# A change to a kernel

A Trainium2 kernel in raw Bass. Each change is traced through the code before it is run; then its result is given, and at the end why.

## The inputs

From the reference program:

~~~python
D_MODEL = 1024
BATCH = 1
SEQ = 256
DEPTH = 4
CTX_LEN = 256
GRID_W = 64
N_MIXERS = 3
EPS = 1e-6
NA_HEADS = 16
NA_HEAD_DIM = D_MODEL // NA_HEADS
NA_KH = 8
NA_KW = 16
NA_SCALE = NA_HEAD_DIM ** -0.5
RET_HEADS = 4
RET_QK_DIM = D_MODEL // RET_HEADS
RET_V_DIM = 2 * D_MODEL // RET_HEADS
RET_CHUNK = 128
ROPE_BASE = 10000.0
CONV_WIDTH = 31
FFN_HIDDEN = 2816
FFN_CONV_WIDTH = 3
N_NA_LAYERS = (DEPTH + 2) // 3
N_RET_LAYERS = (DEPTH + 1) // 3
N_CONV_LAYERS = DEPTH // 3
kernel_name = 'hybrid_na_retnet_conformer_dit'
F32 = jnp.float32
_drawn_inputs = setup_inputs
def setup_inputs(seed: int = 0) -> dict:
    key = jax.random.key(seed)
    ks = iter(jax.random.split(key, 48))
    D = D_MODEL
    def nrm(shape, scale):
        return jax.random.normal(next(ks), shape, F32) * scale
    base_logit = jnp.log(jnp.power(2.0, 5.0 + jnp.arange(RET_HEADS, dtype=F32)) - 1.0)
    return {
        'x': nrm((BATCH, SEQ, D), 1.0),
        'c': nrm((BATCH, D), 1.0),
        'ctx': nrm((BATCH, CTX_LEN, D), 1.0),
        'c_ctx': nrm((D,), 1.0),
        'ada_w': nrm((DEPTH, D, 6 * D), D ** -0.5),
        'ada_b': nrm((DEPTH, 6 * D), 0.02),
        'norm_mix': 1.0 + nrm((DEPTH, D), 0.1),
        'norm_ffn': 1.0 + nrm((DEPTH, D), 0.1),
        'na_w_qkv': nrm((N_NA_LAYERS, D, 3 * D), D ** -0.5),
        'na_w_o': nrm((N_NA_LAYERS, D, D), D ** -0.5),
        'na_q_gain': 1.0 + nrm((N_NA_LAYERS, NA_HEAD_DIM), 0.1),
        'na_k_gain': 1.0 + nrm((N_NA_LAYERS, NA_HEAD_DIM), 0.1),
        'na_rpb': nrm((N_NA_LAYERS, NA_HEADS, 2 * NA_KH - 1, 2 * NA_KW - 1), 0.1),
        'ret_w_q': nrm((N_RET_LAYERS, D, RET_HEADS * RET_QK_DIM), D ** -0.5),
        'ret_w_k': nrm((N_RET_LAYERS, D, RET_HEADS * RET_QK_DIM), D ** -0.5),
        'ret_w_v': nrm((N_RET_LAYERS, D, RET_HEADS * RET_V_DIM), D ** -0.5),
        'ret_w_g': nrm((N_RET_LAYERS, D, RET_HEADS * RET_V_DIM), D ** -0.5),
        'ret_w_o': nrm((N_RET_LAYERS, RET_HEADS * RET_V_DIM, D), (RET_HEADS * RET_V_DIM) ** -0.5),
        'ret_gn_gain': 1.0 + nrm((N_RET_LAYERS, RET_HEADS * RET_V_DIM), 0.1),
        'ret_decay_logit': base_logit + nrm((N_RET_LAYERS, 2, RET_HEADS), 0.1),
        'cv_w_pw1': nrm((N_CONV_LAYERS, D, 2 * D), D ** -0.5),
        'cv_b_pw1': nrm((N_CONV_LAYERS, 2 * D), 0.02),
        'cv_w_dw': nrm((N_CONV_LAYERS, CONV_WIDTH, D), CONV_WIDTH ** -0.5),
        'cv_b_dw': nrm((N_CONV_LAYERS, D), 0.02),
        'cv_ln_g': 1.0 + nrm((N_CONV_LAYERS, D), 0.1),
        'cv_ln_b': nrm((N_CONV_LAYERS, D), 0.02),
        'cv_w_pw2': nrm((N_CONV_LAYERS, D, D), D ** -0.5),
        'cv_b_pw2': nrm((N_CONV_LAYERS, D), 0.02),
        'ffn_w_up': nrm((DEPTH, D, 2 * FFN_HIDDEN), D ** -0.5),
        'ffn_w_dw': nrm((DEPTH, FFN_CONV_WIDTH, FFN_HIDDEN), FFN_CONV_WIDTH ** -0.5),
        'ffn_b_dw': nrm((DEPTH, FFN_HIDDEN), 0.02),
        'ffn_w_down': nrm((DEPTH, FFN_HIDDEN, D), FFN_HIDDEN ** -0.5),
    }
def setup_inputs(seed=0):
    import zlib
    import numpy as np
    out = dict(_drawn_inputs(seed))
    spreads = {}
    factors = {'na_q_gain': 4.091,
     'na_k_gain': 4.361,
     'na_rpb': 8.0,
     'cv_b_pw1': 8.0,
     'cv_b_dw': 8.0,
     'cv_ln_b': 8.0,
     'cv_b_pw2': 6.909,
     'ffn_b_dw': 3.375}
    for name, (base, spread) in spreads.items():
        noise = np.random.default_rng([zlib.crc32(name.encode()), seed]).standard_normal(out[name].shape)
        drawn = base * np.exp(spread * noise) if base else spread * noise
        out[name] = __import__('jax').numpy.asarray(drawn.astype(out[name].dtype))
    for name, factor in factors.items():
        out[name] = (out[name] * factor).astype(out[name].dtype)
    return out
~~~

## The kernel

This version passes the check below. Parts that the changes do not touch are left out, as marked.

~~~python
from contextlib import ExitStack
import numpy as np
import concourse.bass as bass
from concourse import mybir
F32 = mybir.dt.float32
F32R = mybir.dt.float32r
ALU = mybir.AluOpType
ACT = mybir.ActivationFunctionType
AX = mybir.AxisListType.X
P = 128
D = 1024
C = D // P
CTX = 256
SEQ = 256
T = CTX + SEQ
TB = T // P
# ... lines 17 to 19 left out
ALL = slice(0, T)
# ... lines 21 to 36 left out
FFN_H = 2816
FC = FFN_H // P
DOWN = (8, 8, 6)
SLOTS = 4
# ... lines 41 to 46 stand in the diff
        self.first, self.per, self.i = first, per, i
        self.slot = first % SLOTS
        self.n = first + per * i
        self.lap = first // SLOTS + (per // SLOTS) * i
    def ahead(self, k):
        return Step(self.first + k, self.per, self.i)
def plan():
    group, tile, ready = 0, 0, 0
    layers = []
    for layer in range(DEPTH):
        p = {"mix": group, "mix_tile": tile, "mix_ready": ready}
# ... lines 58 to 84 left out
        p["up_tile"] = tile
# ... lines 86 to 89 left out
    return layers, group
def bodies(engine, count, unroll=False):
    if unroll:
        yield from range(count)
# ... lines 94 to 99 stand in the diff
    ctx = ExitStack()
    with ctx:
        def sb(name, shape, dt=F32):
            return ctx.enter_context(nc.sbuf_tensor(name, shape, dt))
        def sem(name):
            return ctx.enter_context(nc.semaphore(name))
        X = sb("X", [P, C, T])
        Hhi = sb("Hhi", [P, C, T], F32R)
        Hlo = sb("Hlo", [P, C, T], F32R)
        Whi = sb("Whi", [P, SLOTS, GROUP], F32R)
        with nc.sbuf_tensor("raw", [P, SLOTS, GROUP], F32) as raw:
            pass
        Wlo = sb("Wlo", [P, SLOTS, GROUP], F32R)
        hb = sb("hb", [P, 2, T])
# ... lines 114 to 119 stand in the diff
        scale = sb("scale", [P, 2, C, 2])
        cfull = sb("cfull", [P, C, 2])
# ... lines 122 to 135 left out
        one = sb("one", [P, P])
# ... lines 137 to 146 left out
        def region(*tensors):
            with ExitStack() as stack:
                return [stack.enter_context(nc.sbuf_tensor(n, s, dt)) for n, s, dt in tensors]
        ada_raw, = region(("ada_raw", [P, 16, GROUP], F32))
        Ghi, Glo, cv = region(("Ghi", [P, FC, T], F32R), ("Glo", [P, FC, T], F32R), ("cv", [P, 2, T], F32))
# ... lines 152 to 166 left out
        U, odd, pooled, prods, Wc, glu_s, zeros = region(
            ("U", [P, 2, T], F32), ("odd", [P, 2, T], F32), ("pooled", [P, 2, T], F32), ("prods", [P, 4, T], F32),
            ("Wc", [P, C, T], F32), ("glu_s", [P, 2, T], F32), ("zeros", [P, T], F32))
        bank = [ctx.enter_context(nc.psum_tensor(f"bank{b}", [P, 512], F32)) for b in range(8)]
# ... lines 171 to 173 left out
        x_loaded = sem("x_loaded")
        hi_split = sem("hi_split")
        lo_split = sem("lo_split")
        weights_used = sem("weights_used")
        tile_free = sem("tile_free")
# ... lines 179 to 181 left out
        ada_rows_made = sem("ada_rows_made")
        rows_copied = sem("rows_copied")
# ... lines 184 to 189 stand in the diff
        norm_scaled = sem("norm_scaled")
        h_hi = sem("h_hi")
        h_ready = sem("h_ready")
# ... lines 193 to 228 left out
        tap_done = sem("tap_done")
        tap_made = sem("tap_made")
        tap_cleared = sem("tap_cleared")
# ... lines 232 to 245 left out
        FREE0 = 4
        SCORED0 = 8
        mid = CONV_W // 2
# ... lines 249 to 257 stand in the diff
                  (rope, cos_sin), (decay, logit), (gn_gain, gn), (cv_bias, cvb), (cv_filter, cvf),
                  (ffn_filter, fff), (ones, one), (head_ones, one_head), (identity, ident), (pick, picker)]
# ... lines 260 to 262 left out
        def _(sp):
# ... lines 264 to 268 left out
            with sp.Fori(1, n_groups // SLOTS) as lap:
                for s in range(SLOTS):
                    sp.wait_ge(weights_used, SLOTS * lap + (s - SLOTS + 1))
                    sp.dma_start(raw[:, s, :], weights[SLOTS * lap + s, :, :]).then_inc(raw_loaded[s], 16)
            last = layers[-1]
            sp.wait_ge(tile_free, FREE0 + last["down_tile"] + C)
            sp.dma_start(out, X[:, :, XT]).then_inc(out_stored, 16)
            sp.wait_ge(out_stored, 16)
        @block.gpsimd
        def _(pool):
            g = nc.gpsimd
            def clear_total(r, tok):
                if r:
# ... lines 282 to 288 stand in the diff
                g.tensor_tensor(total[:, tok], total[:, tok], square[:, c_static % 2, tok], ALU.add)\
# ... lines 290 to 299 stand in the diff
                pool.wait_ge(norm_summed, r + 1)
                for par in range(2):
                    for a in range(6):
                        src = bass.AP(rpb.tensor, j * NA_HEADS * RPB_H * RPB_W + (a + 5 - par) * RPB_W - 48,
                                      [[1, GRID_W], [RPB_H * RPB_W, NA_HEADS], [1, GRID_W]])
                        dst = rel_in[:, :, :].rearrange("p (h a) k -> p h a k", a=6)
                        g.dma_start(dst[64 * par:64 * par + 64, :, a, :], src).then_inc(rel_loaded, 16)
# ... lines 307 to 312 left out
                pool.wait_ge(tile_free, FREE0 + layers[layer]["mix_tile"] + 24)
# ... lines 314 to 316 left out
                for i in bodies(pool, C):
                    for par in range(2):
                        pool.wait_ge(scored, SCORED0 + u0 - n_units + n_units // 2 * (par + 1) + n_units * i)
                        half = slice(64 * par, 64 * par + 64)
                        g.tensor_copy(Qz[half, par, tok], QK[half, i, tok]).then_inc(q_staged, 1)
                pool.wait_ge(q_staged, 2 * C * (j + 1))
# ... lines 323 to 329 stand in the diff
                if layer % 3 == 0:
                    pairs_staged(layer)
                    out_tile = p["mix_tile"] + 24
                elif layer % 3 == 1:
                    def add(dst, a0, b0):
                        return g.tensor_tensor(dst, decay_t[:, 0, a0:a0 + CTX], decay_t[:, 1, b0:b0 + CTX], ALU.add)
                    for h in range(RET_HEADS):
# ... lines 337 to 348 left out
                        add(A[2][:, 0:CTX], P, 3 * P).then_inc(mask_made, 1)
                        add(A[2][:, CTX:T], 0, 2 * P).then_inc(mask_made, 1)
                    out_tile = p["mix_tile"] + 48
                else:
                    g.memset(zeros[:, :], 0.0).then_inc(tap_cleared, 1)
                    pool.wait_ge(tap_cleared, 1)
                    for i in bodies(pool, 4):
                        for k in range(2):
# ... lines 357 to 369 left out
                    out_tile = p["mix_tile"] + 16
# ... lines 371 to 374 left out
        def _(pe):
            t = nc.tensor
            def three(dst, st, w, hi, lo, start, stop):
                t.matmul(dst, Whi[:, st.slot, w], hi, start=start, stop=False)
                t.matmul(dst, Whi[:, st.slot, w], lo, start=False, stop=False)
                return t.matmul(dst, Wlo[:, st.slot, w], hi, start=False, stop=stop)
            def three_moving(dst, st, w, hi, lo, start, stop):
                t.matmul(dst, hi, Whi[:, st.slot, w], start=start, stop=False)
                t.matmul(dst, lo, Whi[:, st.slot, w], start=False, stop=False)
                return t.matmul(dst, hi, Wlo[:, st.slot, w], start=False, stop=stop)
            def tile(index, static, groups, hi, lo, tok, ready=None):
                pe.wait_ge(tile_free, index + 1)
                dst, k, count = bank[static % 4], 0, sum(n for _, n in groups)
                for st, n in groups:
                    pe.wait_ge(lo_split, st.n + 1)
                    for q in range(n):
                        if ready:
                            pe.wait_ge(ready[0], ready[1] + k + 1)
                        last = three(dst[:, tok], st, slice(P * q, P * q + P), hi[:, k, tok], lo[:, k, tok],
# ... lines 394 to 407 stand in the diff
                    pe.wait_ge(raw_loaded[st.slot], 16 * (st.lap + 1))
                    for q in range(2):
                        k = 2 * quarter + q
                        last = t.matmul(bank[b][0:2, :], csilu[:, k, :], raw[:, st.slot, 512 * q:512 * q + 512],
                                        start=k == 0, stop=k == C - 1)
                    last.then_inc(weights_used, 1)
            def ada_cols(index, n_rows=4):
                pe.wait_ge(rows_copied, index + 1)
                for q in range(4):
                    last = t.matmul(bank[7][:, 2 * q:2 * q + 2], rows[0:n_rows, P * q:P * q + P],
# ... lines 418 to 445 stand in the diff
                per = p["qk_per"]
                qk0 = 2 * C * j
                a0 = 4
                def head_sum(k_static, k, tok):
# ... lines 450 to 472 stand in the diff
                units = [(par, b) for par in range(2) for b in blocks]
                pe.wait_ge(tile_free, FREE0 + p["mix_tile"] + 24)
# ... lines 475 to 521 left out
                for c in range(C):
                    if c >= 4:
                        pe.wait_ge(h_ready, p["o_ready"] + c - 3)
# ... lines 525 to 529 left out
                pe.wait_ge(h_ready, p["o_ready"] + C)
                for i in bodies(pe, 2):
                    for m in range(4):
                        st = Step(p["o"] + per // 4 * m, per, i)
                        if layer == 0:
                            for q in range(2):
                                ada(st.ahead(q), 2 * (m % 2) + q)
                            st = st.ahead(2)
                        tile(p["mix_tile"] + 24 + m + 4 * i, m, [(st, C)], Hhi, Hlo, tok)
# ... lines 539 to 549 stand in the diff
                    if h:
                        pe.wait_ge(weighted, 3 * h)
                    for kb in range(TB):
                        dst = bank[kb][:, :] if kb < 2 else bank[2][:, CTX * (kb - 2):CTX * (kb - 1)]
# ... lines 554 to 557 left out
                def mix_values(h):
                    pe.wait_ge(weighted, 3 * h + 3)
                    for b in range(TB):
                        if h:
                            pe.wait_ge(gn_done, TB * (h - 1) + b + 1)
# ... lines 563 to 574 left out
                pe.wait_ge(gn_done, TB * RET_HEADS)
# ... lines 576 to 584 left out
                        tile(p["mix_tile"] + 32 + m + 4 * i, m, [(Step(p["g"] + m, 4, i), C)], Hhi, Hlo, ALL)
                pe.wait_ge(tile_free, FREE0 + p["mix_tile"] + 48)
                for i in bodies(pe, 2):
                    for m in range(4):
                        tile(p["mix_tile"] + 48 + m + 4 * i, m,
# ... lines 590 to 601 stand in the diff
                ada_cols(index + C, 2)
                ada_cols(index + C + 1, 2)
                for c in range(C):
                    pe.wait_ge(tap_done, TAP_FREE + TAP_STEPS * (c + 1))
                    last = t.matmul(bank[4][:, :], one[:, :], Wc[:, c, :], start=c == 0, stop=c == C - 1)
                last.then_inc(ln_stat, 1)
                for c in range(C):
# ... lines 609 to 618 stand in the diff
                per = p["up_per"]
                r = 2 * layer + 1
                if last_layer:
# ... lines 622 to 635 stand in the diff
                for i in bodies(pe, 2, last_layer):
                    for m in range(4):
# ... lines 638 to 668 left out
        def _(act):
# ... lines 670 to 672 left out
                a.activation(Whi[:, st.slot, :], raw[:, st.slot, :], ACT.Copy).then_inc(hi_split, 1)
            def split(st):
# ... lines 675 to 683 stand in the diff
                if gap is not None:
                    act.wait_ge(weights_used, gap + 4)
# ... lines 686 to 695 left out
            def na(layer, p):
# ... lines 697 to 702 left out
                    a.activation(na_root[:, k_static % 4, tok], bank[4 + k_static % 2][:, tok], ACT.Sqrt,
                                 bias=eps[:, :], scale=1.0 / NA_HD).then_inc(qk_root, 1)
# ... lines 705 to 720 stand in the diff
                for i in bodies(act, 2):
                    for quarter in range(4):
                        split(Step(p["v"] + quarter, 4, i))
# ... lines 724 to 756 left out
                for c in range(C):
                    act.wait_ge(o_turned, C * j + c + 1)
                    a.activation(Hhi[:, c, tok], bank[c % 4][:, tok], ACT.Copy).then_inc(h_hi, 1)
# ... lines 760 to 763 left out
            def retention(p):
# ... lines 765 to 777 left out
                for h in range(RET_HEADS):
                    if h + 1 < RET_HEADS:
                        decays(h + 1)
                    act.wait_ge(gn_stat, 2 * TB * (h + 1))
# ... lines 782 to 786 left out
                for i in bodies(act, 4):
                    for m in range(4):
                        st = Step(p["g"] + m, 4, i)
                        act.wait_ge(weights_used, st.n + 1)
# ... lines 791 to 806 left out
                        act.wait_ge(tile_free, FREE0 + p["mix_tile"] + 2 * k + 1 + 4 * i)
# ... lines 808 to 857 left out
                        act.wait_ge(tile_free, FREE0 + p["up_tile"] + m + 1 + 4 * i)
# ... lines 859 to 907 left out
        def _(dve):
            v = nc.vector
            def split_group(st):
                dve.wait_ge(hi_split, st.n + 1)
                v.tensor_tensor(Wlo[:, st.slot, :], raw[:, st.slot, :], Whi[:, st.slot, :].bitcast(F32), ALU.subtract)\
                    .then_inc(lo_split, 1)
            def split(st):
                st = st.ahead(LEAD)
                if not isinstance(st.n, int) or st.n < n_groups:
                    split_group(st)
            def ada_rows(st, b=6, n_rows=4):
                dve.wait_ge(weights_used, st.n + 1)
                v.tensor_copy(rows[0:n_rows, :], bank[b][0:n_rows, :]).then_inc(rows_copied, 1)
            def ada_store(index, layer, s):
                dve.wait_ge(cols_made, index + 1)
# ... lines 923 to 926 left out
            def norm_apply(layer, part, between={}):
                tok = norm_tokens(layer, part)
                r = 2 * layer + part
                if layer == 0:
                    dve.wait_ge(mod_ready, 12 if part else 4)
# ... lines 932 to 937 left out
                v.reciprocal(rstd[:, tok], root[:, tok]).then_inc(norm_rstd, 1)
                dve.wait_ge(norm_rstd, r + 1)
                ready = layers[layer]["ffn_ready" if part else "mix_ready"]
                def low(c):
                    dve.wait_ge(h_hi, ready + c + 1)
# ... lines 943 to 946 left out
                    last.then_inc(h_ready, 1)
                for c in range(C):
                    if c >= 2:
                        dve.wait_ge(h_ready, ready + c - 1)
# ... lines 951 to 959 left out
            def residual(layer, part, src, m, tok, bias=None):
# ... lines 961 to 963 left out
                last.then_inc(tile_free, 1)
            def projected(layer, first, stride, per, tok, unroll=False):
                part = 1 if stride == 3 else 0
                for i in bodies(dve, 2, unroll):
                    for m in range(4):
                        st = Step(first + stride * m, per, i)
                        for q in range(stride - 1):
                            split(st.ahead(q))
                        dve.wait_ge(weights_used, st.ahead(stride - 1).n + 1)
# ... lines 973 to 986 stand in the diff
                per = p["qk_per"]
                qk0 = 2 * C * j
                for part, tok in ((0, XT if last_layer else ALL), (1, ALL)):
                    def normed(m, k, tok):
                        dve.wait_ge(qk_root, qk0 + k + 1)
                        v.reciprocal(na_root[:, m, tok], na_root[:, m, tok]).then_inc(qk_rstd, 1)
                        dve.wait_ge(qk_rstd, qk0 + k + 1)
# ... lines 994 to 1009 stand in the diff
                            s = 4 + 2 * part + i
                            ada_store(s, 0, s)
                        normed(3, 8 * part + 3 + 4 * i, tok)
# ... lines 1013 to 1051 left out
                for c in range(C):
                    dve.wait_ge(h_hi, p["o_ready"] + c + 1)
                    v.tensor_tensor(Hlo[:, c, tok], bank[c % 4][:, tok], Hhi[:, c, tok].bitcast(F32), ALU.subtract)\
                        .then_inc(h_ready, 1)
                if layer:
                    projected(layer, p["o"], 1, 4, tok)
                else:
                    for i in bodies(dve, 2):
                        for m in range(4):
# ... lines 1061 to 1065 left out
                            dve.wait_ge(weights_used, st.ahead(2).n + 1)
# ... lines 1067 to 1071 left out
            def retention(p):
                cos, sin = cos_sin[:, 0, :], cos_sin[:, 1, :]
                for i in bodies(dve, 4):
                    for k in range(2):
                        split(Step(p["mix"] + 2 * k, 4, i))
                        st = Step(p["mix"] + 2 * k + 1, 4, i)
                        dve.wait_ge(weights_used, st.n + 1)
# ... lines 1079 to 1083 left out
                        v.tensor_copy(QKr[:, j, CT], first[:, CT]).then_inc(tile_free, 1)
                        v.tensor_tensor(rope_t[:, 2, :], second[:, XT], sin, ALU.mult)
                        v.tensor_tensor(rope_t[:, 3, :], second[:, XT], cos, ALU.mult)
                        v.tensor_copy(QKr[:, j + 1, CT], second[:, CT]).then_inc(tile_free, 1)
                        dve.wait_ge(tile_free, FREE0 + p["mix_tile"] + 2 * k + 2 + 4 * i)
# ... lines 1089 to 1123 left out
            def conv(p):
# ... lines 1125 to 1127 left out
                index = ADA_SLICES * 3 + 1
                def chunk(i, k, last):
# ... lines 1130 to 1134 left out
                        dve.wait_ge(tile_free, FREE0 + p["mix_tile"] + 2 * k + 1 + 4 * i)
                        dve.sem_inc(tile_free, 1)
                        ada_store(index + c, 3, 2 + c)
                        dve.sem_inc(lo_split, 8 if last else 4)
# ... lines 1139 to 1182 left out
                v.reciprocal(rstd[:, :], root[:, :]).then_inc(ln_mean, 1)
                dve.wait_ge(ln_mean, 3)
                def low(c):
                    dve.wait_ge(h_hi, p["o_ready"] + c + 1)
                    v.tensor_tensor(Hlo[:, c, :], hb[:, c % 2, :], Hhi[:, c, :].bitcast(F32), ALU.subtract)\
                        .then_inc(h_ready, 1)
                for c in range(C):
                    if c >= 2:
                        dve.wait_ge(h_ready, p["o_ready"] + c - 1)
# ... lines 1192 to 1195 left out
                for i in bodies(dve, 2):
                    for m in range(4):
                        st = Step(p["o"] + m, 4, i)
                        c = m + 4 * i
                        dve.wait_ge(weights_used, st.n + 1)
                        dve.wait_ge(tile_free, FREE0 + p["mix_tile"] + 16 + c - 1)
# ... lines 1202 to 1206 left out
            def ffn(layer, p):
# ... lines 1208 to 1211 left out
                for i in bodies(dve, FC // 2):
                    for m in range(4):
# ... lines 1214 to 1225 stand in the diff
                            f = fff[:, layer, bass.ds(j, 1), :]
                            dve.wait_ge(g_ready, FC * layer + k + 1 + 2 * i)
                            v.tensor_scalar(c3, u3, f[:, 0, 1:2], f[:, 0, 3:4], ALU.mult, ALU.add).then_inc(ffn_tap, 1)
                            dve.wait_ge(ffn_tap, 2 * FC * layer + 2 * k + 1 + 4 * i)
                            v.scalar_tensor_tensor(c3[:, :, 1:], u3[:, :, :-1], f[:, 0, 0:1], c3[:, :, 1:],
                                                   ALU.mult, ALU.add).then_inc(ffn_tap, 1)
                            dve.wait_ge(ffn_tap, 2 * FC * layer + 2 * k + 2 + 4 * i)
                            v.scalar_tensor_tensor(c3[:, :, :-1], u3[:, :, 1:], f[:, 0, 2:3], c3[:, :, :-1],
                                                   ALU.mult, ALU.add).then_inc(tile_free, 1)
                            split(st)
                        else:
                            dve.wait_ge(gelu_done, FC * layer + k + 1 + 2 * i)
                            v.tensor_tensor(cv[:, k, tok], cv[:, k, tok], bank[m][:, tok], ALU.mult)\
                                .then_inc(tile_free, 1)
                            split(st)
                            dve.wait_ge(g_hi, FC * layer + k + 1 + 2 * i)
# ... lines 1242 to 1246 left out
            dve.sem_inc(tile_free, FREE0)
# ... lines 1248 to 1268 left out
            for layer, p in enumerate(layers):
                if layer % 3 == 2:
                    first = p["first_ada"]
                    split_group(Step(first + 3))
                    norm_apply(layer, 0, {
                        0: lambda: dve.sem_inc(lo_split, 4),
# ... lines 1275 to 1293 left out
def _tile_groups(w, order=None):
    k, n = w.shape[0] // P, w.shape[1] // P
    tiles = w.reshape(k, P, n, P).transpose(2, 1, 0, 3)
    return tiles[order] if order is not None else tiles
def _whole(w, order=None):
    return _tile_groups(w, order).reshape(-1, P, GROUP)
# ... lines 1300 to 1305 stand in the diff
    for layer in range(DEPTH):
        j = layer // 3
        if layer % 3 == 0:
            qkv = a["na_w_qkv"][j]
# ... lines 1310 to 1317 stand in the diff
            o = a["ret_w_o"][j].reshape(2, D, D)
            o = np.stack([_whole(o[0]), _whole(o[1])], axis=1).reshape(-1, P, GROUP)
            parts += [_whole(a["ret_w_q"][j]), _whole(a["ret_w_k"][j]),
                      _slices(a["ret_w_v"][j]).reshape(-1, P, GROUP), _whole(a["ret_w_g"][j]), o]
        else:
            pw = _whole(a["cv_w_pw1"][j]).reshape(2, C, P, GROUP).transpose(1, 0, 2, 3)
            pw = np.concatenate([ada[layer + 1][2:2 + C], pw], axis=1)
            parts += [ada[layer + 1][1], pw.reshape(-1, P, GROUP),
                      ada[layer + 1][2 + C:].reshape(-1, P, GROUP), _whole(a["cv_w_pw2"][j])]
        up = _whole(a["ffn_w_up"][layer]).reshape(2, FC, P, GROUP).transpose(1, 0, 2, 3).reshape(-1, P, GROUP)
# ... lines 1328 to 1335 stand in the diff
        parts.append(down.reshape(C, P, 3, GROUP).transpose(0, 2, 1, 3).reshape(-1, P, GROUP))
    return np.concatenate(parts)
# ... lines 1338 to 1340 left out
def _constants():
# ... lines 1342 to 1352 left out
    ahead, back = u - P - p, p + 3 * P - u
    dist = np.stack([np.where(ahead >= 0, ahead, FAR), np.where(back >= 0, back, FAR)], axis=1).astype(np.float32)
    head = np.arange(P) // NA_HD
    return {
# ... lines 1357 to 1360 left out
        "pick": np.tile(np.eye(2, dtype=np.float32), (2, 1)),
    }
def kernel(**inputs):
# ... lines 1364 to 1367 left out
    arrays = {
# ... lines 1369 to 1374 left out
        "na_gain": np.tile(np.stack([a["na_q_gain"], a["na_k_gain"]], axis=1), (1, 1, 2)).transpose(2, 0, 1),
# ... lines 1376 to 1394 left out
~~~

## The check

Each version is built for the chip and then run in the instruction-level simulator with its race detector on. The run must end, and the outputs must be finite and agree with the reference within bounds. A version can fail by a data race, a semaphore race, a deadlock, NaN or inf, wrong values, a read of memory that it has not written, or a refusal by the build. The simulator fills memory that was never written with NaN and refuses most reads of bytes that still belong to an earlier tile.

## Change 1, to the kernel above

~~~diff
--- before.py
+++ after.py
@@ -41,6 +41,7 @@
 LEAD = 3
 GROUP = 8 * P
 ADA_SLICES = 6 * D // 512
+TILE_AT, ADA_AT = (0, 2, 5, 7), (1, 3, 4, 6)
 FAR = 1e30
 class Step:
     def __init__(self, first, per=0, i=0):
@@ -94,6 +95,11 @@
     else:
         with engine.Fori(0, count) as i:
             yield i
+def peeled(engine, count):
+    yield 0, True
+    if count > 1:
+        with engine.Fori(1, count) as i:
+            yield i, False
 def build(nc, x, ada_first, weights, ada_in, ada_bias, gain, na_gain, rpb, na_mask, rope, decay, dist, gn_gain,
           cv_bias, cv_filter, ffn_filter, ones, head_ones, identity, pick, out):
     layers, n_groups = plan()
@@ -114,6 +120,7 @@
         total = sb("total", [P, T])
         square = sb("square", [P, 2, T])
         root = sb("root", [P, T])
+        last_square = root
         rstd = sb("rstd", [P, T])
         rows = sb("rows", [4, 512])
         mod = sb("mod", [P, 2, 6 * C, 2])
@@ -184,6 +191,7 @@
         cols_made = sem("cols_made")
         mod_ready = sem("mod_ready")
         sum_step = sem("sum_step")
+        last_squared = sem("last_squared")
         norm_summed = sem("norm_summed")
         norm_root = sem("norm_root")
         norm_rstd = sem("norm_rstd")
@@ -249,9 +257,13 @@
         order = [mid] + [k for k in range(CONV_W) if k != mid]
         taps, pool_taps = order[:CONV_W - POOL_TAPS], order[CONV_W - POOL_TAPS:]
         TAP_STEPS = len(taps) + 2
+        SUM_STEPS = 1 + 2 * (C - 1)
         TAP_FREE = TAP_STEPS + 1
         def norm_tokens(layer, part):
             return XT if layer == DEPTH - 1 and part == 1 else ALL
+        def residual_end(r):
+            p = layers[r // 2]
+            return p["up_tile"] if r % 2 else p["mix_tile"]
         def halves(tok):
             return ((1, XT),) if tok == XT else ((0, CT), (1, XT))
         CONSTS = [(ada_bias, bias_ada), (gain, gains), (na_gain, qk_gain), (na_mask, mask),
@@ -282,7 +294,7 @@
                     pool.wait_ge(norm_summed, r)
                 g.memset(total[:, tok], 0.0).then_inc(sum_step, 1)
             def add_square(r, c, c_static, tok):
-                first = r * (1 + 2 * C) + 1
+                first = r * SUM_STEPS + 1
                 g.tensor_tensor(square[:, c_static % 2, tok], X[:, c, tok], X[:, c, tok], ALU.mult)\
                     .then_inc(sum_step, 1)
                 pool.wait_ge(sum_step, first + 2 * c + 1)
@@ -290,10 +302,9 @@
                     .then_inc(sum_step, 1)
             def after_residual(r, tile0, tok):
                 clear_total(r, tok)
-                for i in bodies(pool, 2):
-                    for m in range(4):
-                        pool.wait_ge(tile_free, FREE0 + tile0 + 1 + m + 4 * i)
-                        add_square(r, 4 * i + m, m, tok)
+                for c in range(C - 1):
+                    pool.wait_ge(tile_free, FREE0 + tile0 + 1 + c)
+                    add_square(r, c, c, tok)
             def pairs_staged(layer):
                 j = layer // 3
                 r = 2 * layer
@@ -323,7 +334,7 @@
             g.memset(eps[:, :], EPS).then_inc(c_ready, 1)
             pool.wait_ge(x_loaded, 16)
             clear_total(0, ALL)
-            for c in range(C):
+            for c in range(C - 1):
                 add_square(0, c, c, ALL)
             for layer, p in enumerate(layers):
                 r = 2 * layer
@@ -394,14 +405,25 @@
                                      k == 0, k == count - 1)
                         k += 1
                     last.then_inc(weights_used, 1)
-            def ada(st, quarter):
+            def two_tiles(index, steps, tok, ready, counts=(1, 1)):
+                pe.wait_ge(tile_free, index + 2)
+                pe.wait_ge(lo_split, steps[1].n + 1)
+                for k in range(C):
+                    pe.wait_ge(h_ready, ready + k + 1)
+                    for m in range(2):
+                        last = three(bank[m][:, tok], steps[m], slice(P * k, P * k + P), Hhi[:, k, tok],
+                                     Hlo[:, k, tok], k == 0, k == C - 1)
+                        if k == C - 1:
+                            last.then_inc(weights_used, counts[m])
+            def ada(st, quarter, used=True):
                 pe.wait_ge(lo_split, st.n + 1)
                 for q in range(2):
                     k = 2 * quarter + q
                     w = slice(512 * q, 512 * q + 512)
                     t.matmul(bank[6][0:4, :], cparts[:, k, :], Whi[:, st.slot, w], start=k == 0, stop=False)
                     last = t.matmul(bank[6][0:4, :], cparts[:, k, :], Wlo[:, st.slot, w], start=False, stop=k == C - 1)
-                last.then_inc(weights_used, 1)
+                if used:
+                    last.then_inc(weights_used, 1)
             def ada_raw_slice(first, per, i, b):
                 for quarter in range(4):
                     st = Step(first + quarter, per, i)
@@ -418,28 +440,35 @@
                                     picker[0:n_rows, :], start=True, stop=True)
                 last.then_inc(cols_made, 1)
             def norm_sum(r, tok):
-                pe.wait_ge(sum_step, (r + 1) * (1 + 2 * C))
-                t.matmul(bank[4][:, tok], one[:, :], total[:, tok], start=True, stop=True).then_inc(norm_summed, 1)
+                pe.wait_ge(sum_step, (r + 1) * SUM_STEPS)
+                t.matmul(bank[4][:, tok], one[:, :], total[:, tok], start=True, stop=False)
+                pe.wait_ge(last_squared, r + 1)
+                t.matmul(bank[4][:, tok], one[:, :], last_square[:, tok], start=False, stop=True)\
+                    .then_inc(norm_summed, 1)
             def gap_slice(first, r, tok, index):
                 for quarter in range(4):
                     ada(Step(first + quarter), quarter)
                     if quarter == 1:
                         norm_sum(r, tok)
                 ada_cols(index)
-            def tokens_major(first, per, count, tile0, V_slices):
-                for i in bodies(pe, count):
-                    for b in range(TB):
-                        pe.wait_ge(tile_free, tile0 + b + 1 + TB * i)
-                    for quarter in range(4):
-                        st = Step(first + quarter, per, i)
-                        pe.wait_ge(lo_split, st.n + 1)
-                        for q in range(2):
-                            k = 2 * quarter + q
-                            for b in range(TB):
-                                tk = slice(P * b, P * b + P)
-                                last = three_moving(bank[b][:, :], st, slice(512 * q, 512 * q + 512),
-                                                    Hhi[:, k, tk], Hlo[:, k, tk], k == 0, k == C - 1)
-                        last.then_inc(weights_used, 1)
+            def tokens_major(first, count, tile0):
+                for i, peeled_off in peeled(pe, count // 2):
+                    for y in range(2):
+                        for b in range(TB):
+                            if not peeled_off:
+                                pe.wait_ge(tile_free, tile0 + b + 1 + TB * (y - 1) + 2 * TB * i)
+                            elif y == 0:
+                                pe.wait_ge(tile_free, tile0 + b + 1)
+                        for quarter in range(4):
+                            st = Step(first + 4 * y + quarter, 8, i)
+                            pe.wait_ge(lo_split, st.n + 1)
+                            for q in range(2):
+                                k = 2 * quarter + q
+                                for b in range(TB):
+                                    tk = slice(P * b, P * b + P)
+                                    last = three_moving(bank[4 * y + b][:, :], st, slice(512 * q, 512 * q + 512),
+                                                        Hhi[:, k, tk], Hlo[:, k, tk], k == 0, k == C - 1)
+                            last.then_inc(weights_used, 1)
             def na(layer, p):
                 j = layer // 3
                 last_layer = layer == DEPTH - 1
@@ -450,23 +479,30 @@
                     pe.wait_ge(qk_squared, qk0 + k + 1)
                     t.matmul(bank[4 + k_static % 2][:, tok], one_head[:, :], na_sq[:, k_static % 2, tok],
                              start=True, stop=True).then_inc(qk_summed, 1)
-                stride = per // 4
                 for part, tok in ((0, XT if last_layer else ALL), (1, ALL)):
-                    for i in bodies(pe, 2):
+                    for i, first in peeled(pe, 2):
+                        start = p["mix"] + 2 * per * part
+                        steps = [Step(start + (TILE_AT[m] if per == 8 else m), per, i) for m in range(4)]
+                        ada_steps = [Step(start + ADA_AT[m], per, i) for m in range(4)]
+                        together = first and part == 0
+                        if together:
+                            if per == 8:
+                                ada(ada_steps[0], 0, used=False)
+                            two_tiles(p["mix_tile"], steps[:2], tok, p["mix_ready"], (1, per // 4))
                         for m in range(4):
                             k = 8 * part + m + 4 * i
-                            st = Step(p["mix"] + 2 * per * part + stride * m, per, i)
-                            if layer == 0:
-                                ada(st, m)
-                                st = st.ahead(1)
-                            tile(p["mix_tile"] + k, m, [(st, C)], Hhi, Hlo, tok,
-                                 (h_ready, p["mix_ready"]) if m == 0 else None)
+                            if per == 8 and m >= 2:
+                                ada(ada_steps[m], m)
+                            if not (together and m < 2):
+                                tile(p["mix_tile"] + k, m, [(steps[m], C)], Hhi, Hlo, tok)
+                            if per == 8 and m < 2 and not (together and m == 0):
+                                ada(ada_steps[m], m)
                             if m:
                                 head_sum(m - 1, k - 1, tok)
                         if layer == 0:
                             ada_cols(a0 + 2 * part + i)
                         head_sum(3, 8 * part + 3 + 4 * i, tok)
-                tokens_major(p["v"], 4, 2, p["mix_tile"] + 16, None)
+                tokens_major(p["v"], 2, p["mix_tile"] + 16)
                 n_units = 4 if last_layer else 8
                 u0 = 0 if layer == 0 else 8 * C
                 blocks = (2, 3) if last_layer else (0, 1, 2, 3)
@@ -539,11 +575,12 @@
                         if layer == 0 and m % 2:
                             ada_cols(8 + m // 2 + 2 * i)
             def retention(p):
-                for i in bodies(pe, 4):
-                    for m in range(4):
-                        tile(p["mix_tile"] + m + 4 * i, m, [(Step(p["mix"] + m, 4, i), C)], Hhi, Hlo, ALL,
-                             (h_ready, p["mix_ready"]) if m == 0 else None)
-                tokens_major(p["v"], 4, 4, p["mix_tile"] + 16, None)
+                for i, first in peeled(pe, 4):
+                    if first:
+                        two_tiles(p["mix_tile"], [Step(p["mix"] + m) for m in range(2)], ALL, p["mix_ready"])
+                    for m in range(2 if first else 0, 4):
+                        tile(p["mix_tile"] + m + 4 * i, m, [(Step(p["mix"] + m, 4, i), C)], Hhi, Hlo, ALL)
+                tokens_major(p["v"], 4, p["mix_tile"] + 16)
                 pe.wait_ge(tile_free, FREE0 + p["mix_tile"] + 32)
                 pe.wait_ge(rope_step, 17)
                 def scores(h):
@@ -590,12 +627,15 @@
                              [(Step(p["o"] + 2 * m, 8, i), 8), (Step(p["o"] + 2 * m + 1, 8, i), 8)], Yhi, Ylo, ALL)
             def conv(p):
                 index = ADA_SLICES * 3 + 1
-                for i in bodies(pe, 4):
+                for i, first in peeled(pe, 4):
                     for k in range(2):
                         ada_raw_slice(p["mix"] + 6 * k, 12, i, 6)
-                        for m in (2 * k, 2 * k + 1):
-                            tile(p["mix_tile"] + m + 4 * i, m, [(Step(p["mix"] + 6 * k + 4 + m % 2, 12, i), C)],
-                                 Hhi, Hlo, ALL, (h_ready, p["mix_ready"]) if m == 0 else None)
+                        steps = [Step(p["mix"] + 6 * k + 4 + m, 12, i) for m in range(2)]
+                        if first and k == 0:
+                            two_tiles(p["mix_tile"], steps, ALL, p["mix_ready"])
+                        else:
+                            for m in range(2):
+                                tile(p["mix_tile"] + 2 * k + m + 4 * i, 2 * k + m, [(steps[m], C)], Hhi, Hlo, ALL)
                         ada_cols(index + k + 2 * i, 2)
                 ada_raw_slice(p["last_ada"], 0, 0, 6)
                 ada_raw_slice(p["last_ada"] + 4, 0, 0, 5)
@@ -609,10 +649,11 @@
                     pe.wait_ge(ln_square, c + 1)
                     t.matmul(bank[5][:, :], one[:, :], square[:, c % 2, :], start=c == 0, stop=c == C - 1)\
                         .then_inc(ln_used, 1)
-                for i in bodies(pe, 2):
-                    for m in range(4):
-                        tile(p["mix_tile"] + 16 + m + 4 * i, m, [(Step(p["o"] + m, 4, i), C)], Hhi, Hlo, ALL,
-                             (h_ready, p["o_ready"]) if m == 0 else None)
+                for i, first in peeled(pe, 2):
+                    if first:
+                        two_tiles(p["mix_tile"] + 16, [Step(p["o"] + m) for m in range(2)], ALL, p["o_ready"])
+                    for m in range(2 if first else 0, 4):
+                        tile(p["mix_tile"] + 16 + m + 4 * i, m, [(Step(p["o"] + m, 4, i), C)], Hhi, Hlo, ALL)
             def ffn(layer, p):
                 last_layer = layer == DEPTH - 1
                 tok = XT if last_layer else ALL
@@ -622,14 +663,20 @@
                     norm_sum(r, tok)
                 else:
                     gap_slice(p["ada"], r, tok, p["ada_index"])
-                for i in bodies(pe, FC // 2):
+                for i, first in peeled(pe, FC // 2):
+                    steps = [Step(p["up"] + (TILE_AT[m] if per == 8 else m), per, i) for m in range(4)]
+                    ada_steps = [Step(p["up"] + ADA_AT[m], per, i) for m in range(4)]
+                    if first:
+                        if per == 8:
+                            ada(ada_steps[0], 0, used=False)
+                        two_tiles(p["up_tile"], steps[:2], tok, p["ffn_ready"], (1, per // 4))
                     for m in range(4):
-                        s = p["up"] + (2 * m if per == 8 else m)
-                        if per == 8:
-                            ada(Step(s, per, i), m)
-                            s += 1
-                        tile(p["up_tile"] + m + 4 * i, m, [(Step(s, per, i), C)], Hhi, Hlo, tok,
-                             (h_ready, p["ffn_ready"]) if m == 0 else None)
+                        if per == 8 and m >= 2:
+                            ada(ada_steps[m], m)
+                        if not (first and m < 2):
+                            tile(p["up_tile"] + m + 4 * i, m, [(steps[m], C)], Hhi, Hlo, tok)
+                        if per == 8 and m < 2 and not (first and m == 0):
+                            ada(ada_steps[m], m)
                     if per == 8:
                         ada_cols(ADA_SLICES * (layer + 1) + 1 + i)
                 per = 4 * len(DOWN)
@@ -675,9 +722,16 @@
                 st = st.ahead(LEAD)
                 if not isinstance(st.n, int) or st.n < n_groups:
                     split_group(st)
+            def square_last(r, tok):
+                if r:
+                    act.wait_ge(tile_free, FREE0 + residual_end(r))
+                else:
+                    act.wait_ge(x_loaded, 16)
+                a.activation(last_square[:, tok], X[:, C - 1, tok], ACT.Square).then_inc(last_squared, 1)
             def norm_apply(layer, part, gap=None, between={}):
                 tok = norm_tokens(layer, part)
                 r = 2 * layer + part
+                square_last(r, tok)
                 act.wait_ge(norm_summed, r + 1)
                 a.activation(root[:, tok], bank[4][:, tok], ACT.Sqrt, bias=eps[:, :], scale=1.0 / D)\
                     .then_inc(norm_root, 1)
@@ -705,16 +759,14 @@
                 a.preload_act_table(ACT.Sqrt)
                 for part, tok in ((0, XT if last_layer else ALL), (1, ALL)):
                     for i in bodies(act, 2):
-                        stride = per // 4
+                        start = p["mix"] + 2 * per * part
                         for m in range(4):
                             k = 8 * part + m + 4 * i
-                            st = Step(p["mix"] + 2 * per * part + stride * m, per, i)
-                            if stride == 2:
-                                split(st)
-                                st = st.ahead(1)
-                            act.wait_ge(weights_used, st.n + 1)
+                            if per == 8:
+                                split(Step(start + 2 * m, per, i))
+                            act.wait_ge(weights_used, Step(start + (TILE_AT[m] if per == 8 else m), per, i).n + 1)
                             a.activation(na_sq[:, m % 2, tok], bank[m][:, tok], ACT.Square).then_inc(qk_squared, 1)
-                            split(st)
+                            split(Step(start + (2 * m + 1 if per == 8 else m), per, i))
                             if m:
                                 root_of(m - 1, k - 1, tok)
                         root_of(3, 8 * part + 3 + 4 * i, tok)
@@ -973,14 +1025,14 @@
                         residual(layer, part, bank[m], m + 4 * i, tok)
                         split(st.ahead(stride - 1))
             def tokens_major(first, count, dst):
-                for i in bodies(dve, count):
-                    for quarter in range(3):
-                        split(Step(first + quarter, 4, i))
-                    st = Step(first + 3, 4, i)
-                    dve.wait_ge(weights_used, st.n + 1)
-                    for b in range(TB):
-                        v.tensor_copy(dst[:, b, bass.ts(i, 512)], bank[b][:, :]).then_inc(tile_free, 1)
-                    split(st)
+                for i in bodies(dve, count // 2):
+                    for y in range(2):
+                        for quarter in range(4):
+                            split(Step(first + 4 * y + quarter, 8, i))
+                        dve.wait_ge(weights_used, Step(first + 4 * y + 3, 8, i).n + 1)
+                        for b in range(TB):
+                            v.tensor_copy(dst[:, b, bass.ts(2 * i + y, 512)], bank[4 * y + b][:, :])\
+                                .then_inc(tile_free, 1)
             def na(layer, p):
                 j = layer // 3
                 last_layer = layer == DEPTH - 1
@@ -994,16 +1046,14 @@
                         v.scalar_tensor_tensor(QK[:, k, tok], bank[m][:, tok], qk_gain[:, j, part:part + 1],
                                                na_root[:, m, tok], ALU.mult, ALU.mult).then_inc(tile_free, 1)
                     for i in bodies(dve, 2):
-                        stride = per // 4
+                        start = p["mix"] + 2 * per * part
                         for m in range(4):
                             k = 8 * part + m + 4 * i
-                            st = Step(p["mix"] + 2 * per * part + stride * m, per, i)
-                            if stride == 2:
+                            if per == 8:
                                 if m == 3:
-                                    ada_rows(st)
-                                split(st)
-                                st = st.ahead(1)
-                            split(st)
+                                    ada_rows(Step(start + ADA_AT[3], per, i))
+                                split(Step(start + 2 * m, per, i))
+                            split(Step(start + (2 * m + 1 if per == 8 else m), per, i))
                             if m:
                                 normed(m - 1, k - 1, tok)
                         if layer == 0:
@@ -1214,12 +1264,12 @@
                         s = p["up"] + (2 * m if per == 8 else m)
                         if per == 8:
                             if m == 3:
-                                ada_rows(Step(s, per, i))
+                                ada_rows(Step(p["up"] + ADA_AT[3], per, i))
                             split(Step(s, per, i))
                             s += 1
                         st = Step(s, per, i)
                         k, j = m // 2, m // 2 + 2 * i
-                        dve.wait_ge(weights_used, st.n + 1)
+                        dve.wait_ge(weights_used, Step(p["up"] + (TILE_AT[m] if per == 8 else m), per, i).n + 1)
                         if m % 2 == 0:
                             u3 = bank[m][:, :].rearrange("p (s n) -> p s n", s=2)[:, s0:2, :]
                             c3 = cv[:, k, :].rearrange("p (s n) -> p s n", s=2)[:, s0:2, :]
@@ -1300,6 +1350,11 @@
 def _slices(w):
     n = w.shape[1] // 512
     return w.reshape(4, 2, P, n, 512).transpose(3, 0, 2, 1, 4).reshape(n, 4, P, GROUP)
+def _with_slices(tiles, slices):
+    out = np.empty((len(slices), 8, P, GROUP), tiles.dtype)
+    out[:, list(TILE_AT)] = tiles.reshape(-1, 4, P, GROUP)
+    out[:, list(ADA_AT)] = slices
+    return out.reshape(-1, P, GROUP)
 def _stream(a):
     ada = [_slices(a["ada_w"][layer]) for layer in range(DEPTH)]
     parts = []
@@ -1310,8 +1365,8 @@
             qk = _whole(qkv[:, :2 * D])
             o = _whole(a["na_w_o"][j])
             if layer == 0:
-                with_qk, with_o = ada[0][4:8].reshape(2 * C, 1, P, GROUP), ada[0][8:12].reshape(C, 2, P, GROUP)
-                qk = np.concatenate([with_qk, qk[:, None]], axis=1).reshape(-1, P, GROUP)
+                with_o = ada[0][8:12].reshape(C, 2, P, GROUP)
+                qk = _with_slices(qk, ada[0][4:8])
                 o = np.concatenate([with_o, o[:, None]], axis=1).reshape(-1, P, GROUP)
             parts += [qk, _slices(qkv[:, 2 * D:]).reshape(-1, P, GROUP), o]
         elif layer % 3 == 1:
@@ -1328,8 +1383,7 @@
         if layer < DEPTH - 1:
             parts.append(ada[layer + 1][0])
             if layer % 3 < 2:
-                rest = ada[layer + 1][1:].reshape(-1, P, GROUP)
-                up = np.stack([rest, up], axis=1).reshape(-1, P, GROUP)
+                up = _with_slices(up, ada[layer + 1][1:])
         parts.append(up)
         down = _tile_groups(a["ffn_w_down"][layer])
         down = np.pad(down, ((0, 0), (0, 0), (0, 24 - FC), (0, 0)))
~~~

### Trace

1. Diff in order.
 - `TILE_AT, ADA_AT`: weight group order inside per-8 blocks. `peeled`: first trip in Python.
 - `last_square = root`: alias. `last_squared`: new semaphore.
 - `SUM_STEPS = 1 + 2 * (C - 1)`: counts of `sum_step`. `residual_end`: a tile count.
 - Pool: squares only channels 0..6; `after_residual` waits `tile_free` for seven tiles.
 - PE: `two_tiles` (banks 0, 1), `ada(used=False)` (bank 6), `norm_sum` as two matmuls (bank 4), `tokens_major` over banks 0-7, users `na`, `retention`, `conv`, `ffn`.
 - ACT: `square_last` writes `root`; `na` waits on `weights_used`.
 - DVE: `tokens_major` banks 0-7, `na` and `ffn` waits on `weights_used`.
 - Host: `_with_slices` reorders the stream.

2. Sum counts. Per round: one memset, then seven multiplies and seven adds, 15. `first = r * 15 + 1`; at c=0 the wait is 15r+2 (memset, multiply), at c=3 15r+8, at c=6 15r+14, and the last add gives 15(r+1), which `norm_sum` awaits. Does `square[:, 0]`, read by add 6, get overwritten by the next round's multiply 0? `clear_total` waits `norm_summed` ≥ r, and PE issued that matmul only after 15r, so add 6 has completed. Closed.

3. The alias. ACT writes `root` after `tile_free` reaches `FREE0 + residual_end(r)`. The residual's channel 7 is then complete. In the norms, the earlier reader, `v.reciprocal(rstd..., root...)`, precedes it through `norm_rstd`, h and the tiles. PE reads `last_square` before `norm_summed`, and ACT's Sqrt overwrites `root` after `act.wait_ge(norm_summed, r + 1)`. For r=0, `x_loaded` covers X. Both matmuls are fp32 and accumulate in bank 4 with start True then False. Closed.

4. Group order in layer 0. Stream: tile0, ada0, tile1, ada1, ada2, tile2, ada3, tile3 at 0..7. First trip on PE: ada0 (group 1, no increment), then `two_tiles` on groups 0 and 2 with counts (1, 2). `weights_used` goes 0→1 when group 0 is finished, then →3 when groups 1 and 2 are both finished. Then groups 3, 4, 5, 6, 7 follow in order. Later trips run 0,1,2,3,4,5,6,7. Can a slot be refilled early? Group 5 needs 2 uses, which arrives only with the +2 after ada0. Closed. The Trainium skill's overview says compute semaphores increment by 1; whether a matmul's increment of 2 is refused is not shown, so a small doubt stays open.

5. Deadlock there? `two_tiles` needs `lo_split` 3, which LEAD=3 supplies. ACT splits group 3, waits 1, splits 4; then 5 (needs 2), waits 3, splits 6. DVE splits 3, 4, then 5, 6 before `normed(0)`. PE ada1 needs group 3, ada2 group 4, tile2 group 5, ada3 group 6, all available; tile3 needs group 7, split by DVE at m=2 after `normed(0)`, fed by `head_sum(0)` already issued at m=1. DVE `ada_rows` at m=3 waits for 7 uses, which ada3 provides. No cycle. The `ffn` order has the same increments. Conv's wait for `lo_split` of mix+5 depends partly on left-out lines.

6. `tokens_major`. First trip, y=0: waits tile0+1..tile0+4, the last equal to FREE0+tile0, so every earlier tile is evacuated. y=1 takes banks 4-7 with no further wait. Are head sums in banks 4, 5 still being read by ACT? `normed` 15 waits `qk_root`, then increments `tile_free`; that closes it. `ada_store` precedes that `normed` on DVE, whose queue is strict FIFO per the Trainium skill's tensor-engine page. Retention, i=1: y=0 waits tile0+b+5 and y=1 waits tile0+b+9, exactly the copies of the same banks. The Step period 8 keeps slots. Closed.

7. Removed waits on Pool. Before, `after_residual` waited `FREE0 + tile0 + 1 + m + 4 * i`, up to FREE0+tile0+8. Now it stops at c=6, FREE0+tile0+7. What did the eighth wait protect beyond X channel 7? Channel 7's squaring is covered by ACT, but Pool also writes shared regions at the start of each layer. For `pairs_staged`, `pool.wait_ge(norm_summed, r + 1)` covers the rel_in DMAs, since that now includes `last_squared`.

8. The conv layer, layer 2. Pool's branch begins with
 `g.memset(zeros[:, :], 0.0).then_inc(tap_cleared, 1)`
 directly after `else:`; between `r = 2 * layer` and the branch there is no wait. The preceding Pool work is the round for r=4 over layer 1's down tiles, whose last `tile_free` wait is now for down tile 6. Its remaining `sum_step` wait concerns Pool's own multiply.

9. Does `zeros` share bytes with anything live? `region` allocates and releases on exit, so successive regions start at one base if nothing permanent is allocated between them (lines 152 to 166 are left out; the printed regions are all released). Bytes per partition before `zeros`: U 4096, odd 4096, pooled 4096, prods 8192, Wc 16384, glu_s 4096 = 40960. So `zeros` spans 40960 to 43008. `Ghi` is 22 × 2048 = 45056 bytes from the same base; bytes 40960 to 43008 are exactly `Ghi[:, 20, :]`.

10. Who reads `Ghi[:, 20, :]`? The down projection sums DOWN = (8, 8, 6), chunks 0..21, for each of eight output tiles. Down tile 7 of layer 1 reads chunk 20 in its third group. Pool may pass its last wait once DVE has evacuated down tile 6, while PE can still be inside tile 7. Is PE ordered before Pool by another path? Pool's `clear_total(4)` waited `norm_summed` 4, which belongs to layer 1's ffn norm, before the up projection. The r=4 norm's `norm_summed` 5 would suffice, but Pool does not wait for it before the memset. In the old code `tile_free` FREE0+down_tile+8 needed DVE's residual of tile 7, hence PE's last read. That edge is gone and nothing printed replaces it.

11. Could Pool's seven square/add pairs make it safe in time? That would be luck, not an edge; the race detector looks for ordering. Lines 371 to 374 are left out; they must hold the `after_residual` calls, and a separate wait there is not visible. The retention branch's writes to `A` may have the same exposure one layer earlier; lines 337 to 348 are left out.

12. Weighing. The group permutation, double-banked values, and the aliased `root` all close. The removed eighth wait leaves Pool's memset of `zeros` unordered against PE's reads of `Ghi` chunk 20 in layer 1's last down tile. A possible refusal of an increment of 2 and a hidden conv stall rank below it. The forecast is a data race in SBUF, reported at or before the entry to the conv layer.

Verdict before the run: it fails with a data race (chance of passing: 13 in 100).

### Result

The version failed with a data race.

~~~text
RaceCondition: Single-core race (core 0)
WRITE(pooled) without proper synchronization with prior op READ(Ghi) which is PE instruction #6757, but this WRITE is only synchronized with PE instructions through #6742.
Prior Instruction I-4585 :  PE Matmult out=[dt.float32@bank3_set:[[512, 128], [1, 512]]] in=[dt.float32r@Ghi_set+2048:[[11264, 128], [1, 512]], dt.float32r@Wlo_set+1536:[[4096, 128], [1, 128]]] start_tensor_calc=False stop_tensor_calc=False tile_size=(128, 128) tile_position=(0, 0) 
Current Instruction I-370 :  PL TensorTensor wait:S[tap_done]>=R[Pool_tmp_367] out=[dt.float32@pooled_set:[[1024, 128], [1, 512]]] in=[dt.float32@zeros_set:[[512, 128], [1, 512]], dt.float32@zeros_set:[[512, 128], [1, 512]]] op=AluOpType.add  update:S[tap_cleared]++1
~~~

## Trying a fix

Step 10 found it: PE #6743 to #6757 are down tile 7's first fifteen matmuls, so Pool's #6742 is tile 6's end. `pooled` overlays `Ghi` chunks 4 and 5; +2048 is chunk 4. `after_residual` regains the eighth wait, ahead of every later branch, `A` writes included.

~~~diff
--- before.py
+++ after.py
@@ -306,4 +306,5 @@
                     pool.wait_ge(tile_free, FREE0 + tile0 + 1 + c)
                     add_square(r, c, c, tok)
+                pool.wait_ge(tile_free, FREE0 + tile0 + C)
             def pairs_staged(layer):
                 j = layer // 3
~~~

The wait follows the seventh pair, so Pool leaves `after_residual` only once DVE has evacuated tile 7, after PE's last `Ghi` read. The old loop held the same threshold, and `sum_step` keeps fifteen counts before it, so no new cycle appears. The likely danger is hidden behind it: conv's `two_tiles` needs both `lo_split` groups before either tile, and some of those splits stand in left-out lines. Layer 3 is also untried. Chance of passing: 81 in 100.

The patched version passed the check.

The run confirms that the wait closes the race, and that no stall or second fault was behind it; the patched version was not run on a chip. It is a cure: Pool's squares and sums stay ahead of the wait, and the move to ACT is kept. Pool gives up the head start on conv's `memset` and clears. A `tile_free` wait before conv's `memset` would be narrower. That `A` needed it was a guess at left-out lines.

## Why change 1 failed

The rule is that two unordered accesses to shared bytes, one of them a write, are a race. It comes from the message; the overlap comes from the code. Before the change, Pool's own wait for the last residual tile protected conv's scratch writes. A chip can be harmed: the Trainium skill's architecture page says engines are independent unless a semaphore stands between them, so Pool may overwrite operands that PE has not yet read.

The trace in hindsight. The trace's forecast of a data race was right. Steps 7 to 10 decided it: the missing eighth wait, and conv scratch laid over `Ghi`. Step 9's 40960 and 43008 recount correctly.

Step 12 is false in "reported at or before the entry to the conv layer". The reported write is the clear of `pooled` inside the branch, which carries a `tap_done` wait. The `zeros` and chunk 20 pair is exposed by the same missing edge but was not reported.

The message's offset bears out the common base that step 9 left conditional on omitted lines. The run got past the build, so step 4's increment of 2 was not refused, and the patched version's pass settles the conv stall that step 5 left open. Step 11's retention exposure rested on left-out lines. The patch orders those writes too, so its pass does not show whether they needed it.

To carry over. When a loop's last wait moves to another engine along with its work, list every later access of the first engine that relied on that wait, including writes to scratch that overlays another tensor's bytes, and check that some other edge still orders each one.
